# Transformer layer with two attention groups and a gated convolutional feed-forward

A Trainium2 kernel in Tile, and a series of changes to it. Each change is traced through the code, then its result is given.

The kernel runs a list of steps, each with a weight load, an optional weight sum, a split of the weights into F32R high and low parts, matmuls and an optional follow-up generator; the constants `LOAD, SUM, SPLIT = 6, 4, 2` set how many steps ahead the first three are emitted. Weights arrive by DMA in `wraw` tiles (five slots), ACT and DVE split them into `whi` and `wlo`, and PE multiplies them with split token tiles in `hT`. The opening steps transpose and scale `x2` into `hT`; the input projections that follow use seven-product block multiplication on the first eight token tiles, whose combinations `token_sums` builds in `oFox` and stores in `sums`. Generators on `following`, `after`, `running` and `others` interleave the attention heads, norms and evictions with the matmuls. The framework derives the semaphore waits between conflicting accesses from the order in which the code emits them, and gives out tile slots at first writes.

## The inputs

The reference program's inputs, by name, type and shape:

~~~text
x: float32 [1, 256, 2048]
attn_norm: float32 [1, 2048]
w_in: float32 [1, 2048, 6152]
b_forget: float32 [1, 8]
q_norm: float32 [1, 128]
k_norm: float32 [1, 128]
out_norm_fox: float32 [1, 1024]
out_norm_sb: float32 [1, 1024]
w_out: float32 [1, 2048, 2048]
ffn_norm: float32 [1, 2048]
w_up: float32 [1, 2048, 11264]
conv_w: float32 [1, 3, 11264]
conv_b: float32 [1, 11264]
w_down: float32 [1, 5632, 2048]
~~~

## The kernel

This version passes the check below. Parts that the changes do not touch are left out, as marked.

~~~python
from collections import deque
from contextlib import ExitStack
import concourse.bass as bass
import concourse.tile as tile
from concourse import mybir
from concourse._compat import with_exitstack
from concourse.masks import make_identity
F32 = mybir.dt.float32
F32R = mybir.dt.float32r
AF = mybir.ActivationFunctionType
ALU = mybir.AluOpType
AX = mybir.AxisListType
P = 128
D = 2048
S = 256
NT = S // P
KT = D // P
HD = 128
NH = 8
WF = NH * HD
IN_COLS = 6 * WF + NH
DFF = 5632
NFT = DFF // P
EPS = 1e-6
BIG = -1.0e30
QSCALE = HD ** -0.5
C_ID, C_TRI, C_ONE = (P * i for i in range(3))
C_ROW = 3 * P
R_H = 0
C_MF = C_ROW + R_H + NH
C_MS, C_NTRI, C_NONE = (C_MF + P * i for i in range(1, 4))
C_COLS = C_MF + 4 * P
LOAD, SUM, SPLIT = 6, 4, 2
STAGGER = 3
FFN_PARTS = [(f, min(f + 8, NFT)) for f in range(0, NFT, 8)]
# ... lines 36 to 55 left out
):
# ... lines 57 to 66 left out
    const = ctx.enter_context(tc.tile_pool(name="const", bufs=1))
    small = ctx.enter_context(tc.tile_pool(name="small", bufs=2))
    big = ctx.enter_context(tc.tile_pool(name="big", bufs=1))
    wraw = ctx.enter_context(tc.tile_pool(name="wraw", bufs=5))
    whi = ctx.enter_context(tc.tile_pool(name="whi", bufs=3))
    wlo = ctx.enter_context(tc.tile_pool(name="wlo", bufs=3))
    psb = ctx.enter_context(tc.tile_pool(name="psb", bufs=4, space=bass.MemoryType.PSUM))
    psu_ctx = ExitStack()
    psu = psu_ctx.enter_context(tc.tile_pool(name="psu", bufs=1, space=bass.MemoryType.PSUM))
    psa = None
    def f32(t):
        return t.bitcast(F32)
    NC2 = 2 * NFT
    prow = const.tile([50, P], F32, name="prow")
    act.dma_start(prow[:KT, :], attn_norm[0].rearrange("(n p) -> n p", p=P))
    act.preload_act_table_set("natural_log_exp_and_others")
    cs = const.tile([P, C_MF], F32, name="cs")
    bf = const.tile([P, NH], F32, name="bf")
    pcol = const.tile([P, 50], F32, name="pcol")
    ga = const.tile([P, KT], F32, name="ga")
    gq = const.tile([P, 1], F32, name="gq")
    junk = const.tile([P, 512], F32, name="junk")
    ccol = const.tile([P, 4, NC2], F32, name="ccol")
    R2 = const.tile([P, S], F32, name="R2")
    rstd1 = const.tile([P, NT], F32, name="rstd1")
    headR = const.tile([P, NH], F32R, name="headR")
    nrstd1 = const.tile([P, NT], F32, name="nrstd1")
    hT = big.tile([P, KT, 2, S], F32R, name="hT")
    xp = xf.rearrange("(t p) d -> p t d", p=P)
    def region(name):
        c = ExitStack()
        return c, c.enter_context(tc.tile_pool(name=name, bufs=1, side="right"))
    x_ctx, x_pool = region("xa")
    x2 = x_pool.tile([P, NT, D], F32, name="xa")
    def load_x(k, n, queue=nc.sync):
        queue.dma_start(x2[:, :, k * P : (k + n) * P], xp[:, :, k * P : (k + n) * P])
# ... lines 103 to 106 left out
    ones = cs[:, C_ONE : C_ONE + P]
    g_ffn = pcol[:, KT : 2 * KT]
    g_fox, g_sb = pcol[:, 2 * KT : 2 * KT + NH], pcol[:, 2 * KT + NH : 2 * KT + 2 * NH]
    g_q, g_k = pcol[:, 48:49], pcol[:, 49:50]
    actx = ExitStack()
    late = actx.enter_context(tc.tile_pool(name="late", bufs=1))
    at = actx.enter_context(tc.tile_pool(name="at", bufs=1))
    tmp = actx.enter_context(tc.tile_pool(name="tmp", bufs=2))
    def rows_tile(name, which, dtype=F32):
        return late.tile([P, 512], dtype, name=name, tag=f"rows{which}", bufs=4)
    masks = rows_tile("masks", 1)
    def load_parameters():
        r0 = KT
        for src, n in (
            (ffn_norm, KT), (out_norm_fox, NH), (out_norm_sb, NH), (q_norm, 1), (k_norm, 1)
        ):
            nc.sync.dma_start(prow[r0 : r0 + n, :], src[0].rearrange("(n p) -> n p", p=P))
            r0 += n
        nc.sync.dma_start(cs[:, P:], cst[:, P:C_MF])
        nc.sync.dma_start(masks, cst[:, C_MF:])
        nc.sync.dma_start(bf, b_forget.to_broadcast([P, NH]))
    def rsqrt(out_, ss, scale, n, gap=2):
        a = small.tile([P, n], F32, name="rs_a", tag=f"rs_a{n}")
        y = small.tile([P, n], F32, name="rs_y", tag=f"rs_y{n}")
        u = small.tile([P, n], F32, name="rs_u", tag=f"rs_u{n}")
        dve.tensor_scalar(a, ss, scale, EPS, op0=ALU.mult, op1=ALU.add)
        for _ in range(gap):
            yield
        act.activation(y, a, AF.Ln)
        act.activation(y, y, AF.Exp, scale=-0.5)
        dve.tensor_tensor(u, a, y, op=ALU.mult)
        dve.tensor_tensor(u, u, y, op=ALU.mult)
        dve.tensor_scalar(u, u, -0.5, 1.5, op0=ALU.mult, op1=ALU.add)
        dve.tensor_tensor(out_, y, u, op=ALU.mult)
    def columns(dst, rows, n):
        pp = psb.tile([P, 512], F32, name="pp", tag="t")
        nc.tensor.transpose(pp[:, :n], rows, ident[:n, :n])
        dve.tensor_copy(dst, pp[:, :n])
    def transposed(k, n=2):
        ps = psb.tile([P, 2, S], F32, name="ps_x", tag="t")
        for j in range(n):
            for t in range(NT):
                nc.tensor.transpose(
                    ps[:, j, t * P : (t + 1) * P], x2[:, t, (k + j) * P : (k + j + 1) * P], ident
                )
        return ps
    def split_tokens(ps, k, g, n=2):
        for j in range(n):
            i = k + j
            act.activation(hT[:, i, 0, :], ps[:, j, :], AF.Identity, scale=g[:, i : i + 1])
            dve.scalar_tensor_tensor(
                hT[:, i, 1, :], ps[:, j, :], g[:, i : i + 1], f32(hT[:, i, 0, :]),
                op0=ALU.mult, op1=ALU.subtract,
            )
    def squares(ss, c):
        for t in range(NT):
            act.activation(
                junk, x2[:, t, c * 512 : (c + 1) * 512], AF.Square, accum_out=ss[:, t, c : c + 1]
            )
    def token_factors(rstd, ss):
        ssum = small.tile([P, NT], F32, name="ssum", tag="ssum")
        dve.tensor_reduce(ssum, ss, axis=AX.X, op=ALU.add)
        yield from rsqrt(rstd, ssum, 1.0 / D, NT)
    steps, following, after, waiting, running, others = [], [], [], deque(), [], []
    ready = set()
    hooks = {}
    ticks = [0, -STAGGER]
    turn = [0]
    def new_step(load, sums, prepare, matmuls, follow=None):
        steps.append((load, sums, prepare, matmuls, follow))
    def advance(tasks):
        tasks[:] = [g for g in tasks if next(g, g) is not g]
    def tick():
        ticks[0] += 1
        if waiting and ticks[0] - ticks[1] >= STAGGER:
            running.append(waiting.popleft())
            ticks[1] = ticks[0]
        advance(running)
        advance(others)
    def acc_tile(name):
        nonlocal psa
        if psa is None:
            psu_ctx.close()
            psa = ctx.enter_context(
                tc.tile_pool(name="psa", bufs=1, space=bass.MemoryType.PSUM, reuse_waits="tile")
            )
        turn[0] ^= 1
        return psa.tile([P, 2, 512], F32, name=name, tag=f"acc{turn[0]}")
    def bank_tile(name, slot):
        return psu.tile([P, 512], F32, name=name, tag=f"bank{slot}")
    def load(src):
        raw = wraw.tile([P, 2048], F32, name="w_raw", tag="w_raw")
        a, b = src.shape[1:]
        nc.sync.dma_start(raw[:, : a * b].rearrange("p (a b) -> p a b", a=a), src)
        return raw
    def cast(raw, n, copy):
        hi = whi.tile([P, 2048], F32R, name="w_hi", tag="w_hi")
        lo = wlo.tile([P, 2048], F32R, name="w_lo", tag="w_lo")
        copy(hi[:, :n], raw[:, :n])
        return hi, lo
    def split(raw, a, b):
        return subtracted(raw, *cast(raw, a * b, act.copy), a, b)
    def subtracted(raw, hi, lo, a, b):
        n = a * b
        dve.tensor_tensor(lo[:, :n], raw[:, :n], f32(hi[:, :n]), op=ALU.subtract)
        return (
            hi[:, :n].rearrange("p (a b) -> p a b", a=a),
            lo[:, :n].rearrange("p (a b) -> p a b", a=a),
        )
    def rows_of(w, k0, n, c0, cols):
        return w[k0 * P : (k0 + n) * P, c0 : c0 + cols].rearrange("(k p) c -> p k c", p=P)
    def in_three(accs, parts, n, lhs, starts, stops, cut=None, middle=None):
        hi, lo = parts
        order = [(i, l, hi) for i in range(n) for l in range(2)] + [(i, 0, lo) for i in range(n)]
        for j, (i, l, r) in enumerate(order):
            if middle and 2 * j == len(order):
                middle()
            for t, o in enumerate(accs):
                nc.tensor.matmul(
                    o, lhs(i, l, t), r[:, i, :] if cut is None else r[:, i, cut], start=starts and j == 0,
                    stop=stops and j == 3 * n - 1, skip_group_check=len(accs) == 1 and not starts,
                )
    def middle():
        tick()
    def of_half(h, part, t):
        return h[:, part, t * P : (t + 1) * P]
    def of_tokens(k0):
        return lambda i, part, t: of_half(hT[:, k0 + i], part, t)
    def pieces(w, k0, n, c0, cols, matmuls, follow=None):
        mem = {}
        def loads():
            mem["raw"] = load(rows_of(w, k0, n, c0, cols))
        def prepare():
            mem["parts"] = split(mem["raw"], n, cols)
        new_step(loads, None, prepare, lambda: matmuls(mem["parts"]), follow)
    V0 = 2 * WF
    B0 = 3 * WF + NH
    VC = 344
    oFox = late.tile([P, NH, S], F32, name="oFox")
    oSb = []
    ssq = [late.tile([P, S], F32, name=f"ssq{i}") for i in range(2)]
    masksR = at.tile([P, 4 * P], F32R, name="masksR")
    ntri = masksR[:, 2 * P :]
    maskF, maskB = (f32(masksR[:, i * P : (i + 1) * P]).unsqueeze(1).to_broadcast([P, 2, P]) for i in range(2))
    lf = at.tile([P, 4, NT, NH], F32, name="lf")[:, 0]
    chi = at.tile([P, S], F32R, name="chi")
    cR = at.tile([P, 3 * P], F32R, name="cR")
    ss1 = const.tile([P, NT, 4], F32, name="ss1")
    ss2 = const.tile([P, NT, 4], F32, name="ss2")
    def heads_tile(name):
        return at.tile([P, 4, S], F32, name=name, tag="qk", bufs=2)
    def open_outputs():
        if not oSb:
            o = at.tile([P, 4, 2, S], F32R, name="oSb", tag="v")
            oSb.extend(o[:, i] for i in range(4))
    started = {"fox": 0, "sb": 0}
    tile_of = {}
    def opening():
# ... lines 265 to 270 left out
        def piece(i):
            k0, n = starts[i], sizes[i]
            def loads():
                if i == 0:
                    load_x(*x_loads[i])
                mem["raw", i] = load(rows_of(wi, k0, n, V0, 2 * VC))
                if 0 < i < 6:
                    load_x(*x_loads[i])
                if i == 7:
                    load_parameters()
            def tokens():
                if n == 1 and i == 0:
                    columns(ga, prow[:KT, :], KT)
                    ps, mem["ps"] = (transposed(j, 1) for j in range(2))
                    hi, lo = cast(mem["raw", 0], 2 * VC, dve.tensor_copy)
                    split_tokens(ps, 0, ga, 1)
                    mem["parts", 0] = subtracted(mem["raw", 0], hi, lo, 1, 2 * VC)
                elif n == 1:
                    split_tokens(mem["ps"], 1, ga, 1)
                    mem["parts", 1] = split(mem["raw", 1], 1, 2 * VC)
                else:
                    split_tokens(transposed(k0), k0, ga)
                    mem["parts", i] = split(mem["raw", i], 2, 2 * VC)
                if k0 % 4 == 2:
                    squares(ss1, k0 // 4)
                if i == last:
                    ready.add("x")
            def matmuls():
                if i == 0:
                    banks.extend([bank_tile(f"acc_v{t}", 2 * j + t) for t in range(NT)] for j in range(2))
                if n == 1:
                    hi, lo = mem["parts", i]
                    for l, w in ((0, hi), (1, hi), (0, lo)):
                        for j in range(2):
                            for t in range(NT):
                                nc.tensor.matmul(
                                    banks[j][t][:, :VC], of_half(hT[:, k0], l, t),
                                    w[:, 0, j * VC : (j + 1) * VC], start=i == l == 0 and w is hi, stop=False,
                                )
                else:
                    for j in range(2):
                        in_three(
                            [banks[j][t][:, :VC] for t in range(NT)], mem["parts", i], 2, of_tokens(k0),
                            False, i == last, cut=slice(j * VC, (j + 1) * VC),
                        )
                if i + 2 <= last:
                    tokens_of[i + 2]()
            tokens_of.append(tokens)
            def follow():
                v = tile_of["v"] = at.tile([P, NT, WF], F32, name="vA", tag="v")
                for j in range(2):
                    for t in range(NT):
                        act.activation(
                            v[:, t, j * VC : (j + 1) * VC], banks[j][t][:, :VC], AF.Identity,
                            scale=rstd1[:, t : t + 1],
                        )
                    yield
            new_step(loads, None, tokens if i < 2 else None, matmuls, follow if i == last else None)
        tokens_of = []
        for i in range(len(sizes)):
            piece(i)
    opening()
    V_END = len(steps)
    def last_values():
        cell = []
        n_v = WF - 2 * VC
        def piece(kq):
            def matmuls(parts):
                if kq == 0:
                    cell.extend(psb.tile([P, 512], F32, name="acc_v", tag="t") for _ in range(NT))
                in_three([o[:, :VC] for o in cell], parts, 4, of_tokens(4 * kq), kq == 0, kq == 3)
            def follow():
                v = tile_of["v"]
                for t in range(NT):
                    act.activation(
                        v[:, t, 2 * VC :], cell[t][:, :n_v], AF.Identity, scale=rstd1[:, t : t + 1]
                    )
                    dve.scalar_tensor_tensor(
                        lf[:, t, :], cell[t][:, n_v:VC], rstd1[:, t : t + 1], bf, op0=ALU.mult, op1=ALU.add
                    )
                others.append(gates())
                yield
            pieces(wi, 4 * kq, 4, V0 + 2 * VC, VC, matmuls, follow if kq == 3 else None)
        for kq in range(4):
            piece(kq)
    def gates():
        yield
        la = tmp.tile([P, NT, NH], F32, name="la", tag="la", bufs=1)
        act.activation(la, lf, AF.Abs)
        act.activation(la, la, AF.Exp, scale=-1.0)
        act.activation(la, la, AF.Ln, bias=1.0)
        dve.scalar_tensor_tensor(lf, lf, 0.0, la, op0=ALU.min, op1=ALU.subtract)
        lrep = tmp.tile([P, NT, 16, NH], F32, name="lrep", tag="t1")
# ... lines 364 to 367 left out
        pc = psb.tile([P, 512], F32, name="pc", tag="t")
# ... lines 369 to 376 left out
        for c, b in ((0, P), (P, S)):
            dve.tensor_tensor(cR[64:, c : c + b], pc[64:, :b], f32(chi[64:, :b]), op=ALU.subtract)
    last_values()
    T5, S2, S4, T7 = (0, 1), (1, 1), (1, 0), (0, 0)
    sums_cell = []
    def token_sums():
        h = oFox
        raw = oFox.rearrange("p k s -> p (k s)")
        for k in range(0, 8, 2):
            ks = slice(k, k + 2)
            dve.tensor_tensor(h[:, ks], f32(hT[:, ks, 0, :]), f32(hT[:, ks, 1, :]), op=ALU.add)
            yield
        a11, a21, a12, a22 = h[:, :4, :P], h[:, :4, P:], h[:, 4:, :P], h[:, 4:, P:]
        dve.tensor_tensor(a11, a11, a21, op=ALU.subtract)
        yield
        dve.tensor_tensor(a21, a21, a22, op=ALU.subtract)
        yield
        dve.scalar_tensor_tensor(a22, a11, -1.0, a22, op0=ALU.mult, op1=ALU.subtract)
        yield
        dve.tensor_tensor(a12, a12, a22, op=ALU.add)
        while "x" not in ready:
            yield
        x_ctx.close()
        ctx_s, pool = region("sums")
        s = pool.tile([P, 4096 + 16], F32R, name="sums")[:, :4096].rearrange(
            "p (l n i s) -> p l n i s", l=2, n=2, i=4
        )
        sums_cell.extend((ctx_s, s))
        s2 = s.rearrange("p l n i s -> p l (n i s)")
        act.copy(s2[:, 0], raw)
        yield
        dve.tensor_tensor(s2[:, 1], raw, f32(s2[:, 0]), op=ALU.subtract)
    def of_sums(q):
        n, t = q
        return lambda i, p, _: sums_cell[1][:, p, n, i, t * P : (t + 1) * P]
    def of_raw(kb, t):
        return lambda i, p, _: of_half(hT[:, 4 * kb + i], p, t)
    def unit(c_first, c_second, dst, done):
        cols = (c_first, c_second)
        w11, w12, w21, w22 = (rows_of(wi, 4 * h, 4, cols[n], 512) for h in range(2) for n in range(2))
        mem, bank = {}, {}
        slots = dict(zip("acbe", (0, 1, 2, 3) if turn[0] else (2, 3, 0, 1)))
        turn[0] ^= 1
        def r(t, negative=False):
            return (nrstd1 if negative else rstd1)[:, t : t + 1]
        def product(name, new, lhs, weights, load_=(), sums=None, plus=None, follow=None):
            parts = []
            def loads():
                for key, src in load_:
                    mem[key] = load(src)
                if plus is not None:
                    nc.gpsimd.dma_start(
                        mem[weights].rearrange("p (a b) -> p a b", a=4), plus, accum_op=ALU.add
                    )
            def prepare():
                parts.extend(split(mem[weights], 4, 512))
            def matmuls():
                if new:
                    bank[name] = bank_tile(f"bank_{name}", slots[name])
                in_three([bank[name]], parts, 4, lhs, new, True)
            new_step(loads, sums, prepare, matmuls, follow)
        def plain(n, kq, order, follow=None):
            def matmuls(parts):
                for m, (t, name) in enumerate(order):
                    if m:
                        middle()
                    if name not in bank:
                        bank[name] = bank_tile(f"bank_{name}", slots[name])
                    in_three(
                        [bank[name]], parts, 4, lambda i, p, _: of_half(hT[:, 8 + 4 * kq + i], p, t),
                        name == "e" and kq == 0, True,
                    )
            pieces(wi, 8 + 4 * kq, 4, cols[n], 512, matmuls, follow)
        def sum_of(other):
            return lambda: dve.tensor_tensor(mem["11"], mem["11"], mem[other], op=ALU.add) and None
        out = {}
        def evict(name, n, t, negative=False):
            def follow():
                if not out:
                    out.update(dst())
                act.activation(out[n, t], bank[name], AF.Identity, scale=r(t, negative))
                yield
            return follow
        def add(name, n, t, negative=False):
            dve.scalar_tensor_tensor(
                out[n, t], bank[name], r(t, negative), out[n, t], op0=ALU.mult, op1=ALU.add
            )
        def then_add(*what):
            def follow():
                yield
                for w in what:
                    add(*w)
            return follow
        def finish():
            act.activation(out[0, 1], bank["a"], AF.Identity, scale=r(1))
            yield
            add("c", 0, 0)
            others.append(done(out))
        product("a", True, of_raw(0, 0), "11", [("11", w11)], follow=evict("a", 0, 0))
        product("c", True, of_raw(1, 0), "21", [("21", w21)])
        product("b", True, of_sums(T5), "11", [("12", w12)], sum_of("12"), follow=evict("b", 1, 1))
        plain(1, 0, [(1, "e"), (0, "b")])
        product("a", False, of_sums(S2), "11", [("22", w22)], sum_of("22"), follow=evict("a", 1, 0, True))
        plain(1, 1, [(1, "e"), (0, "b")], then_add(("e", 1, 1)))
        product("a", False, of_sums(T7), "12", plus=w22, follow=then_add(("a", 1, 1, True)))
        product("b", False, of_sums(S4), "22", follow=then_add(("b", 1, 0)))
        plain(0, 0, [(0, "c"), (1, "a")])
        product("a", False, of_raw(1, 1), "11", plus=w21)
        plain(0, 1, [(1, "a"), (0, "c")], finish)
    def row_tiles(name, which):
        def make():
            return {(n, t): rows_tile(f"{name}{n}{t}", which) for n in range(2) for t in range(NT)}
        return make
    def to_heads(rows, keys, scales):
        for n in (1, 0):
            dst = tile_of[keys[n]] = heads_tile(keys[n])
            pss = []
            for t in range(NT):
                ps = psb.tile([P, 4, P], F32, name="ps_h", tag="t")
                for h in range(4):
                    nc.tensor.transpose(ps[:, h, :], rows[n, t][:, h * HD : (h + 1) * HD], ident)
                pss.append(ps)
            yield
            for t in range(NT):
                act.activation(dst[:, :, t * P : (t + 1) * P], pss[t], AF.Identity, scale=scales[n])
    def fox_rows(half):
        def done(rows):
            order = [(1, 0), (1, 1), (0, 1), (0, 0)]
            ss = small.tile([P, 4, 4], F32, name="ss", tag="ss")
            rn = small.tile([P, 4, 4], F32, name="rn", tag="rn")
            for m, nt in enumerate(order):
                for h in range(4):
                    act.activation(
                        junk[:, :HD], rows[nt][:, h * HD : (h + 1) * HD], AF.Square,
                        accum_out=ss[:, m, h : h + 1],
                    )
                if m < 3:
                    yield
            flat = "p a b -> p (a b)"
            yield from rsqrt(rn.rearrange(flat), ss.rearrange(flat), 1.0 / HD, 16)
            for m, nt in enumerate(order):
                r3 = rows[nt].rearrange("p (h d) -> p h d", h=4)
                dve.tensor_tensor(r3, r3, rn[:, m, :].unsqueeze(2).to_broadcast([P, 4, HD]), op=ALU.mult)
                if m % 2:
                    yield
            while started["fox"] < 4 * half:
                yield
            yield from to_heads(rows, (f"qA{half}", f"kA{half}"), (gq, g_k))
            for h in range(4 * half, 4 * half + 4):
                waiting.append(fox_head(h, half))
        return done
    def sb_rows(half):
        def done(rows):
            while started["fox"] < NH or started["sb"] < 4 * half:
                yield
            if half:
                yield
                yield
            yield from to_heads(rows, (f"qB{half}", f"kB{half}"), (QSCALE, 1.0))
            ready.add(f"qB{half}")
            if "vB" in ready:
                start_sb(half)
        return done
    def start_sb(half):
        for h in range(4 * half, 4 * half + 4):
            waiting.append(sb_head(h, half))
    def value_rows():
        tile_of["vB"] = row_tiles("vB", 1)()
        return tile_of["vB"]
    def values_done(rows):
        ready.add("vB")
        for half in range(2):
            if f"qB{half}" in ready:
                start_sb(half)
        yield
    def squared(po, group, h):
        if h == 0:
            act.activation(ssq[group], po, AF.Square)
        else:
            sq = tmp.tile([P, S], F32, name="osq", tag="t1")
            act.activation(sq, po, AF.Square)
            return sq
    def fox_head(h, half):
# ... lines 560 to 563 left out
        ps = psb.tile([P, 512], F32, name="ps_s", tag="t")[:, : 3 * P].rearrange("p (a b) -> p a b", a=3)
# ... lines 565 to 573 left out
        nm = small.tile([P, NT], F32, name="nm", tag="nm", bufs=4)
# ... lines 575 to 578 left out
        l = small.tile([P, NT], F32, name="l", tag="l", bufs=4)
        pr = tmp.tile([P, 3, P], F32, name="pr", tag="pr")
# ... lines 581 to 583 left out
        rl = small.tile([P, NT], F32, name="rl", tag="rl", bufs=4)
# ... lines 585 to 589 left out
        pt = psb.tile([P, 512], F32, name="ps_p", tag="t")[:, : 3 * P].rearrange("p (a b) -> p a b", a=3)
# ... lines 591 to 593 left out
        pT = tmp.tile([P, 3, P], F32, name="pT", tag="pT")
        act.copy(pT, pt)
        yield
        po = psb.tile([P, S], F32, name="ps_o", tag="t")
# ... lines 598 to 600 left out
        yield
        act.activation(oFox[:, h, :], po, AF.Identity, scale=g_fox[:, h : h + 1])
        sq = squared(po, 0, h)
        if sq is not None:
            dve.tensor_tensor(ssq[0], ssq[0], sq, op=ALU.add)
    def sb_head(h, half):
        q, k = tile_of[f"qB{half}"][:, h % 4, :], tile_of[f"kB{half}"][:, h % 4, :]
        v = [tile_of["vB"][half, t] for t in range(NT)]
        ps = psb.tile([P, 512], F32, name="ps_z", tag="t")[:, : 3 * P].rearrange("p (a b) -> p a b", a=3)
# ... lines 610 to 618 left out
        e = tmp.tile([P, 3 * P], F32, name="e", tag="pr")
        act.activation(e, zz, AF.Abs)
        act.activation(e, e, AF.Exp, scale=-1.0)
        act.activation(e, e, AF.Ln, bias=1.0)
        dve.scalar_tensor_tensor(e, zz, 0.0, e, op0=ALU.max, op1=ALU.add)
        yield
        yield
        sps = tmp.tile([P, 2, 3 * P], F32R, name="sps", tag="sps")
# ... lines 627 to 635 left out
        w = tmp.tile([P, 3, P], F32, name="w", tag="pT")
        act.activation(w, ps, AF.Exp)
        yield
        po = psb.tile([P, S], F32, name="ps_o", tag="t")
        hs = slice((h % 4) * HD, (h % 4 + 1) * HD)
        mm(po, v[0][:, hs], w[:, 0:2, :].rearrange("p a b -> p (a b)"), start=True, stop=False)
        mm(po[:, P:], v[1][:, hs], w[:, 2, :], start=False, stop=True)
        yield
        open_outputs()
        if h >= 4:
            oSb.append(rows_tile(f"oSb{h}", 0, F32R).rearrange("p (a s) -> p a s", a=2))
        o = oSb[h]
        act.activation(o[:, 0, :], po, AF.Identity, scale=g_sb[:, h : h + 1])
        sq = squared(po, 1, h)
        dve.scalar_tensor_tensor(
            o[:, 1, :], po, g_sb[:, h : h + 1], f32(o[:, 0, :]), op0=ALU.mult, op1=ALU.subtract
        )
        if sq is not None:
            dve.tensor_tensor(ssq[1], ssq[1], sq, op=ALU.add)
    unit(0, WF, row_tiles("rA", 0), fox_rows(0))
    unit(512, WF + 512, row_tiles("rB", 1), fox_rows(1))
    unit(B0, B0 + WF, row_tiles("rC", 0), sb_rows(0))
    unit(B0 + 2 * WF, B0 + 2 * WF + 512, value_rows, values_done)
    D_UNIT = len(steps)
    unit(B0 + 512, B0 + WF + 512, row_tiles("rD", 0), sb_rows(1))
    W_OUT = len(steps)
    fox_cells = [
        hT[:, NH + 4 * p : NH + 4 * p + 4].rearrange("p k a s -> p (k a) s") for p in range(2)
    ]
    def fox_sums():
        h = oFox
        a11, a21, a12, a22 = h[:, :4, :P], h[:, :4, P:], h[:, 4:, :P], h[:, 4:, P:]
        dve.tensor_tensor(a11, a11, a21, op=ALU.subtract)
# ... lines 669 to 677 left out
    def fox_sum(q):
        n, t = q
        ts = slice(t * P, (t + 1) * P)
        return lambda i, p, _: fox_cells[p][:, 4 * n + i, ts]
    def out_unit(c0):
        w11, w12, w21, w22 = (rows_of(wo, 4 * h, 4, c0 + n * 512, 512) for h in range(2) for n in range(2))
        mem, bank = {}, {}
        def product(name, new, lhs, weights, to, load_=(), sums=None, plus=None, negative=False, first=False):
            parts = []
            n, t = to
            def loads():
                for key, src in load_:
                    mem[key] = load(src)
                if plus is not None:
                    nc.gpsimd.dma_start(
                        mem[weights].rearrange("p (a b) -> p a b", a=4), plus, accum_op=ALU.add
                    )
            def prepare():
                parts.extend(split(mem[weights], 4, 512))
            def matmuls():
                if new:
                    bank[name] = bank_tile(f"bank_{name}", 2 + "ab".index(name[0]))
                in_three([bank[name]], parts, 4, lhs, new, True)
                if first:
                    following.append(norm_of_heads(0, rgs[0]))
                    next(following[-1])
            def follow():
                while "rg0" not in ready:
                    yield
                xs = x2[:, t, c0 + n * 512 : c0 + (n + 1) * 512]
                r = (nrg0 if negative else rgs[0])[:, t : t + 1]
                dve.scalar_tensor_tensor(xs, bank[name], r, xs, op0=ALU.mult, op1=ALU.add)
            new_step(loads, sums, prepare, matmuls, follow)
        def sum_of(other):
            return lambda: dve.tensor_tensor(mem["11"], mem["11"], mem[other], op=ALU.add) and None
# ... lines 713 to 719 left out
    def split_fox(h):
        act.copy(hT[:, h : h + 4, 0, :], oFox[:, h : h + 4, :])
        yield
        dve.tensor_tensor(
            hT[:, h : h + 4, 1, :], oFox[:, h : h + 4, :], f32(hT[:, h : h + 4, 0, :]), op=ALU.subtract
        )
    def norm_of_heads(group, rg):
        pg = psb.tile([P, NT], F32, name="pg", tag="t")
        for t in range(NT):
            nc.tensor.matmul(
                pg[:, t : t + 1], ssq[group][:, t * P : (t + 1) * P], ones[:, 0:1],
                start=t == 0, stop=t == NT - 1,
            )
        yield
        yield from rsqrt(rg, pg, 1.0 / WF, NT, 2 - group)
        if group == 0:
            dve.tensor_scalar(nrg0, rg, -1.0, None, op0=ALU.mult)
        ready.add(f"rg{group}")
    rgs = [const.tile([P, NT], F32, name=f"rg{i}") for i in range(2)]
    nrg0 = const.tile([P, NT], F32, name="nrg0")
    rstd2 = const.tile([P, NT], F32, name="rstd2")
    def next_rows(c):
        pairs = [(k, transposed(k)) for k in (4 * c, 4 * c + 2)]
        following.append(rows_split(pairs))
        yield
    def rows_split(pairs):
        for k, ps in pairs:
            split_tokens(ps, k, g_ffn)
            if k < KT - 4:
                yield
    cells = {}
    def out_rows(group, c, kh):
        def matmuls(parts):
# ... lines 753 to 757 left out
            if group == 1 and kh == 1:
                while waiting or running:
                    tick()
            heads = [hT[:, 4 * kh + i] for i in range(4)] if group == 0 else oSb[4 * kh : 4 * kh + 4]
# ... lines 762 to 768 left out
        def follow():
# ... lines 770 to 777 left out
            if group == 1:
# ... lines 779 to 781 left out
                if c == 3:
                    for _ in token_factors(rstd2, ss2):
                        pass
                    for t in range(NT):
                        dg2.append(small.tile([P, P], F32, name="dg", tag="dg"))
# ... lines 787 to 789 left out
    ORDER = [None, (2, 0), None, (2, 1), None, (3, 0), None, None, None, (3, 1), None]
# ... lines 791 to 798 left out
    FFN = len(steps)
    ff = fu = crow = None
    up, tokens = [], []
    def open_feed_forward():
        nonlocal ff, fu, crow
        actx.close()
        ff = ctx.enter_context(tc.tile_pool(name="ff", bufs=2))
        fu = ctx.enter_context(tc.tile_pool(name="fu", bufs=1))
        crow = ff.tile([NC2, 4, P], F32, name="crow", tag="val", bufs=1)
        nc.sync.dma_start(crow[:, :3, :], conv_w[0].rearrange("w (n p) -> n w p", p=P))
        nc.sync.dma_start(crow[:, 3, :], conv_b[0].rearrange("(n p) -> n p", p=P))
        up.extend(fu.tile([P, 2, 2 + S], F32, name=f"up{i}") for i in range(2))
        for u in up:
            dve.memset(u[:, :, 0:2], 0.0)
    def parameters():
        pr = psb.tile([P, S], F32, name="pr", tag="t")
        for t in range(NT):
            nc.tensor.matmul(pr[:, t * P : (t + 1) * P], ones, dg2[t], start=t == 0, stop=t == NT - 1)
        dve.tensor_copy(R2, pr)
        tokens.append(R2)
        pc = psb.tile([P, 4, NC2], F32, name="pcc", tag="t")
        for i in range(4):
            nc.tensor.transpose(pc[:, i, :], crow[:, i, :], ident[:NC2, :NC2])
        dve.tensor_copy(ccol, pc)
    class Part:
        def __init__(self, f_lo, f_hi):
            self.f_lo, self.f_hi = f_lo, f_hi
            self.pairs, self.gates, self.sums = [], [], []
    def convolved(ps, f0, tag, bufs):
        u = up[f0 // 2 % 2 ^ (f0 >= NFT)]
        yield
        t2 = ff.tile([P, 2, S], F32, name="t2", tag="t2")
        act.copy(t2, ps[:, :, S:])
        dve.tensor_tensor(t2, ps[:, :, :S], t2, op=ALU.add)
        R = tokens[0].unsqueeze(1).to_broadcast([P, 2, S])
# ... lines 834 to 836 left out
        a = ff.tile([P, 2, S], F32, name=tag, tag=tag, bufs=bufs)
        taps = [ff.tile([P, 2, S], F32, name="tap", tag="t2") for _ in range(2)]
# ... lines 839 to 854 left out
    def gate_follows(part, ps, f0):
        a = yield from convolved(ps, f0, "gate", 4)
        yield
        act.activation(a, a, AF.Silu)
        part.gates.append(a)
    def val_follows(part, ps, f0):
# ... lines 861 to 864 left out
        g2 = ff.tile([P, 2, 2, S], F32R, name="g2", tag="g2", bufs=7)
# ... lines 866 to 869 left out
        if f0 == part.f_hi - 2 and len(part.pairs) == 4:
# ... lines 871 to 879 left out
            for gs in both:
                s = ff.tile([P, 2, 2, 2, S], F32R, name="s", tag="s")
# ... lines 882 to 893 left out
            def loads():
                mem["raw"] = load(rows_of(wu, 8 * kh, 8, c0, 2 * P))
            def prepare():
                mem["parts"] = split(mem["raw"], 8, 2 * P)
# ... lines 898 to 917 left out
    def added(c, ps, t, op=ALU.add):
        adds[t, c] = adds.get((t, c), 0) + 1
        done = adds[t, c] == (1 if t and c % 1024 == 0 else 2) * (len(FFN_PARTS) - 1) + 1
        last_one = done and (t, c) == (NT - 1, 1024)
        for queue, h, n in ((nc.sync, 0, 256), (act, 256, 256)) if last_one else ((nc.sync, 0, 512),):
            xs = x2[:, t, c + h : c + h + n]
            dve.tensor_tensor(xs, xs, ps[:, h : h + n], op=op)
            if done:
                queue.dma_start(of[t * P : (t + 1) * P, c + h : c + h + n], xs)
        yield
    def down_in_seven(part, c0):
# ... lines 929 to 932 left out
        def of_pairs(h, t):
            return lambda i, p, _: part.pairs[2 * h + i // 2][:, p, i % 2, t * P : (t + 1) * P]
        def of_part_sums(q):
            n, t = q
            return lambda i, p, _: part.sums[i // 2][:, p, n, i % 2, t * P : (t + 1) * P]
        def product(bank, new, lhs, weights, to, op=ALU.add, load_=None, sums=None, plus=None):
            t, h = to
            def loads():
                for name, src in load_ or ():
                    mem[name] = load(src)
                if plus is not None:
                    nc.gpsimd.dma_start(
                        mem[weights].rearrange("p (a b) -> p a b", a=4), plus, accum_op=ALU.add
                    )
            def prepare():
                mem["parts", bank, to] = split(mem[weights], 4, 512)
            def matmuls():
                if new:
                                        mem[bank] = psb.tile([P, 512], F32, name=bank, tag="t")
                in_three([mem[bank]], mem["parts", bank, to], 4, lhs(), new, True)
            new_step(
                loads, sums, prepare, matmuls, lambda: added(c0 + 512 * h, mem[bank], t, op)
            )
        def sum_of(a, b, into):
            def sums():
                dve.tensor_tensor(mem[into], mem[a], mem[b], op=ALU.add)
            return sums
# ... lines 960 to 973 left out
    def down_plain(part, c, final=False):
        n = (part.f_hi - part.f_lo) // 4
        cell = []
        def piece(kh):
            mem = {}
            def loads():
                mem["raw"] = load(rows_of(wd, part.f_lo + 4 * kh, 4, c, 512))
            def prepare():
                mem["parts"] = split(mem["raw"], 4, 512)
            def matmuls():
                if kh == 0 and final:
                    acc = acc_tile("acc")
                    cell.extend(acc[:, t, :] for t in range(NT))
                elif kh == 0:
                    cell.extend(psb.tile([P, 512], F32, name="bank_a", tag="t") for _ in range(NT))
                in_three(
                    cell, mem["parts"], 4,
                    lambda i, p, t: of_half(part.pairs[2 * kh + i // 2][:, :, i % 2], p, t),
                    kh == 0, kh == n - 1,
                )
            def follow():
                for t in range(NT):
                    yield from added(c, cell[t], t)
            new_step(loads, None, prepare, matmuls, follow if kh == n - 1 else None)
        for kh in range(n):
            piece(kh)
            yield
    last = None
    for f_lo, f_hi in FFN_PARTS:
# ... lines 1003 to 1007 left out
        if last is None:
            behind = []
        elif f_hi < NFT:
            behind = [g for c in (0, 1024) for g in [down_in_seven(last, c)] * 7]
        else:
# ... lines 1013 to 1022 left out
    def plainly(c):
        return down_plain(part, c, final=True)
    for c in (None, None, None, 0, None, 512, None, 1536, None, 1024, None):
        next(second if c is None else plainly(c))
    def factors1():
        yield from token_factors(rstd1, ss1)
        dve.tensor_scalar(nrstd1, rstd1, -1.0, None, op0=ALU.mult)
    def head_parameters():
        columns(pcol, prow, 50)
        dve.tensor_copy(headR, cs[:, C_ROW + R_H : C_ROW + R_H + NH])
        dve.tensor_copy(masksR, masks)
        dve.tensor_scalar(gq, g_q, QSCALE, None, op0=ALU.mult)
    def reload_x():
        nonlocal x2
        sums_cell[0].close()
        x2 = ctx.enter_context(tc.tile_pool(name="xb", bufs=1, side="right")).tile([P, NT, D], F32, name="xb")
        for c in range(4):
            load_x(4 * c, 4, nc.gpsimd)
    def begin(task):
        next(task)
        after.append(task)
    hooks[V_END - 3] = lambda: following.append(factors1())
    hooks[V_END - 1] = head_parameters
    hooks[1] = lambda: begin(token_sums())
    hooks[D_UNIT + 7] = reload_x
    hooks[D_UNIT + 8] = lambda: following.append(split_fox(0))
    hooks[D_UNIT + 9] = lambda: following.append(split_fox(4))
    hooks[W_OUT - 1] = lambda: begin(fox_sums())
    hooks[FFN + 1] = parameters
    for n in range(-LOAD, len(steps) + 8):
        def at_step(ahead, what):
            if 0 <= n + ahead < len(steps) and steps[n + ahead][what]:
                return steps[n + ahead][what]()
        if n == FFN:
# ... lines 1057 to 1064 left out
        tick()
        if n in hooks:
            hooks[n]()
        if 0 <= n < len(steps) and steps[n][4]:
            following.append(steps[n][4]())
def _constants():
    import numpy as np
# ... lines 1072 to 1085 left out
_INS = [
# ... lines 1087 to 1089 left out
_OUTS = [((1, S, D), "float32")]
def kernel(**inputs):
# ... lines 1092 to 1100 left out
    for name, a in given.items():
        arrays[f"in_{name}_dram"] = a
        args.append(nc.dram_tensor(f"in_{name}_dram", a.shape, _mybir.dt.from_np(a.dtype), kind="ExternalInput").ap())
    for i, (shape, dtype) in enumerate(_OUTS):
        dt = _mybir.dt.from_np(_np.dtype(dtype))
        args.append(nc.dram_tensor(f"out_{i}_dram", shape, dt, kind="ExternalOutput").ap())
# ... lines 1107 to 1112 left out
~~~

## The check

Each version is built for the chip and then run in the instruction-level simulator with its race detector on. The run must end, and the outputs must be finite and agree with the reference within bounds. A version can fail by a data race (a PSUM bank conflict among them), a semaphore race, a deadlock, NaN or inf, wrong values, a read of memory that it has not written, or a refusal by the build. The simulator fills memory that was never written with NaN and refuses most reads of bytes that still belong to an earlier tile. Tile gives a tile its slot at its first write; tiles of one tag take their slots in the order in which the code first writes them, while other ready work may be reordered; a deadlock over slots is found when the kernel is built.

## Change 1, to the kernel above

~~~diff
--- before.py
+++ after.py
@@ -150,9 +150,11 @@
                     ps[:, j, t * P : (t + 1) * P], x2[:, t, (k + j) * P : (k + j + 1) * P], ident
                 )
         return ps
-    def split_tokens(ps, k, g, n=2):
+    def split_tokens(ps, k, g, n=2, whole=False):
         for j in range(n):
             i = k + j
+            if whole and i < KT // 2:
+                act.activation(oFox[:, i, :], ps[:, j, :], AF.Identity, scale=g[:, i : i + 1])
             act.activation(hT[:, i, 0, :], ps[:, j, :], AF.Identity, scale=g[:, i : i + 1])
             dve.scalar_tensor_tensor(
                 hT[:, i, 1, :], ps[:, j, :], g[:, i : i + 1], f32(hT[:, i, 0, :]),
@@ -283,13 +285,13 @@
                     columns(ga, prow[:KT, :], KT)
                     ps, mem["ps"] = (transposed(j, 1) for j in range(2))
                     hi, lo = cast(mem["raw", 0], 2 * VC, dve.tensor_copy)
-                    split_tokens(ps, 0, ga, 1)
+                    split_tokens(ps, 0, ga, 1, True)
                     mem["parts", 0] = subtracted(mem["raw", 0], hi, lo, 1, 2 * VC)
                 elif n == 1:
-                    split_tokens(mem["ps"], 1, ga, 1)
+                    split_tokens(mem["ps"], 1, ga, 1, True)
                     mem["parts", 1] = split(mem["raw", 1], 1, 2 * VC)
                 else:
-                    split_tokens(transposed(k0), k0, ga)
+                    split_tokens(transposed(k0), k0, ga, 2, True)
                     mem["parts", i] = split(mem["raw", i], 2, 2 * VC)
                 if k0 % 4 == 2:
                     squares(ss1, k0 // 4)
@@ -382,17 +384,11 @@
     def token_sums():
         h = oFox
         raw = oFox.rearrange("p k s -> p (k s)")
-        for k in range(0, 8, 2):
-            ks = slice(k, k + 2)
-            dve.tensor_tensor(h[:, ks], f32(hT[:, ks, 0, :]), f32(hT[:, ks, 1, :]), op=ALU.add)
-            yield
         a11, a21, a12, a22 = h[:, :4, :P], h[:, :4, P:], h[:, 4:, :P], h[:, 4:, P:]
         dve.tensor_tensor(a11, a11, a21, op=ALU.subtract)
-        yield
         dve.tensor_tensor(a21, a21, a22, op=ALU.subtract)
         yield
         dve.scalar_tensor_tensor(a22, a11, -1.0, a22, op0=ALU.mult, op1=ALU.subtract)
-        yield
         dve.tensor_tensor(a12, a12, a22, op=ALU.add)
         while "x" not in ready:
             yield
@@ -1043,7 +1039,7 @@
         after.append(task)
     hooks[V_END - 3] = lambda: following.append(factors1())
     hooks[V_END - 1] = head_parameters
-    hooks[1] = lambda: begin(token_sums())
+    hooks[V_END] = lambda: begin(token_sums())
     hooks[D_UNIT + 7] = reload_x
     hooks[D_UNIT + 8] = lambda: following.append(split_fox(0))
     hooks[D_UNIT + 9] = lambda: following.append(split_fox(4))
~~~

The change has split_tokens write the first eight scaled token tiles straight from PSUM into oFox, drops the hT additions from token_sums, and starts that task at V_END. Two things are to be checked: whether all eight oFox tiles are written before token_sums reads or overwrites them, and whether the sums tile is filled before the first matmul that reads it through of_sums.

`split_tokens` writes `oFox[:, i, :]` for every `i < KT // 2`, tiles 0 to 7. Opening pieces 0 and 1 carry one tile each and later ones two, so these tiles belong to pieces 0 to 4. Piece 4's `tokens` is called by `tokens_of[i + 2]()` in piece 2's `matmuls`. The hook at `V_END` comes behind every opening piece, so all eight writes precede the first subtraction in code, and the recorded dependencies make DVE wait for ACT. The later `split_tokens(ps, k, g_ffn)` leaves `whole` False.

Inside `token_sums`, the first turn emits both subtractions, so `a22` is read before its own update. The last opening piece has already added `"x"`, so the second turn emits `a22` and `a12`, closes `x_ctx`, extends `sums_cell` and copies the high part; the third writes `s2[:, 1]`. Four `last_values` steps and two products come before `of_sums(T5)`, which puts its matmuls at step `V_END + 6`. Two resumptions therefore have five whole passes of the main loop between, and `sums` is complete when PE reads it.

Verdict: it passes the check.

Result: the version passed the check.

## Change 2, on top of change 1

~~~diff
--- before.py
+++ after.py
@@ -1039,7 +1039,7 @@
         after.append(task)
     hooks[V_END - 3] = lambda: following.append(factors1())
     hooks[V_END - 1] = head_parameters
-    hooks[V_END] = lambda: begin(token_sums())
+    hooks[1] = lambda: begin(token_sums())
     hooks[D_UNIT + 7] = reload_x
     hooks[D_UNIT + 8] = lambda: following.append(split_fox(0))
     hooks[D_UNIT + 9] = lambda: following.append(split_fox(4))
~~~

The change starts token_sums at step 1 instead of step V_END, while oFox is still filled by split_tokens in the opening steps. Two things are to be checked: whether every oFox tile behind a11, a21 and a22 is written before the first two subtractions are emitted, and whether no split_tokens write to oFox comes after a subtraction on the same tile.

`tokens_of[i + 2]()` is called at the end of `matmuls` of opening piece `i`. Pieces 0 and 1 carry tiles 0 and 1, piece 2 carries tiles 2 and 3, piece 3 tiles 4 and 5, piece 4 tiles 6 and 7. In pass 1 the newest call is `tokens_of[3]()`, so `oFox` holds tiles 0 to 5. The hook at 1 calls `begin`, whose `next(task)` emits everything up to the first `yield`, which is both subtractions. The first uses `a11` and `a21`, tiles 0 to 3, all written. The second reads `a22 = h[:, 4:, P:]`, tiles 4 to 7, and the second halves of tiles 6 and 7 have never been written.

Tiles 6 and 7 get their `act.activation(oFox[:, i, :], ...)` in pass 2, from piece 2's `matmuls`. In code that write follows the subtraction that reads those tiles, so the dependency recorded makes the write wait for the read, never the reverse. DVE therefore reads unwritten `oFox` bytes, and a chip would fold stale data into `a21`.

Verdict: it reads memory that it has not written, or goes out of bounds.

Result: the version read memory that it had not written, or went out of bounds.

~~~text
RuntimeError: Attempt to read data for sbuf tensor oFox_114 (id: 21) accessed memory that's partially uninitialized
~~~

## Change 3, to the kernel above

This one passes the check and is taken as given; later changes start from it.

~~~diff
--- before.py
+++ after.py
@@ -467,6 +467,14 @@
                 for w in what:
                     add(*w)
             return follow
+        def early_columns():
+            act.activation(out[0, 1], bank["g"], AF.Identity, scale=r(1))
+            yield
+            add("c", 0, 0)
+        def add_last():
+            add("a", 0, 1)
+            others.append(done(out))
+            yield
         def finish():
             act.activation(out[0, 1], bank["a"], AF.Identity, scale=r(1))
             yield
~~~

## Change 4, on top of change 3

~~~diff
--- before.py
+++ after.py
@@ -380,19 +380,15 @@
     T5, S2, S4, T7 = (0, 1), (1, 1), (1, 0), (0, 0)
     sums_cell = []
     def token_sums():
-        h = oFox
-        raw = oFox.rearrange("p k s -> p (k s)")
-        for k in range(0, 8, 2):
-            ks = slice(k, k + 2)
-            dve.tensor_tensor(h[:, ks], f32(hT[:, ks, 0, :]), f32(hT[:, ks, 1, :]), op=ALU.add)
-            yield
+        raw = wraw.tile([P, 2048], F32, name="h_sum", tag="w_raw")
+        h = raw.rearrange("p (k s) -> p k s", k=8)
+        dve.tensor_tensor(h, f32(hT[:, :8, 0, :]), f32(hT[:, :8, 1, :]), op=ALU.add)
+        yield
         a11, a21, a12, a22 = h[:, :4, :P], h[:, :4, P:], h[:, 4:, :P], h[:, 4:, P:]
         dve.tensor_tensor(a11, a11, a21, op=ALU.subtract)
-        yield
         dve.tensor_tensor(a21, a21, a22, op=ALU.subtract)
         yield
         dve.scalar_tensor_tensor(a22, a11, -1.0, a22, op0=ALU.mult, op1=ALU.subtract)
-        yield
         dve.tensor_tensor(a12, a12, a22, op=ALU.add)
         while "x" not in ready:
             yield
@@ -411,7 +407,7 @@
         return lambda i, p, _: sums_cell[1][:, p, n, i, t * P : (t + 1) * P]
     def of_raw(kb, t):
         return lambda i, p, _: of_half(hT[:, 4 * kb + i], p, t)
-    def unit(c_first, c_second, dst, done):
+    def unit(c_first, c_second, dst, done, late_sums=False):
         cols = (c_first, c_second)
         w11, w12, w21, w22 = (rows_of(wi, 4 * h, 4, cols[n], 512) for h in range(2) for n in range(2))
         mem, bank = {}, {}
@@ -440,11 +436,13 @@
                 for m, (t, name) in enumerate(order):
                     if m:
                         middle()
-                    if name not in bank:
+                    if name not in bank and name == "g":
+                        bank[name] = psb.tile([P, 512], F32, name="bank_g", tag="t")
+                    elif name not in bank:
                         bank[name] = bank_tile(f"bank_{name}", slots[name])
                     in_three(
                         [bank[name]], parts, 4, lambda i, p, _: of_half(hT[:, 8 + 4 * kq + i], p, t),
-                        name == "e" and kq == 0, True,
+                        kq == 0 and (name in "eg" or late_sums and name == "c"), True,
                     )
             pieces(wi, 8 + 4 * kq, 4, cols[n], 512, matmuls, follow)
         def sum_of(other):
@@ -482,12 +480,18 @@
             others.append(done(out))
         product("a", True, of_raw(0, 0), "11", [("11", w11)], follow=evict("a", 0, 0))
         product("c", True, of_raw(1, 0), "21", [("21", w21)])
+        if late_sums:
+            plain(0, 0, [(0, "c"), (1, "g")])
+            plain(0, 1, [(0, "c"), (1, "g")], early_columns)
         product("b", True, of_sums(T5), "11", [("12", w12)], sum_of("12"), follow=evict("b", 1, 1))
         plain(1, 0, [(1, "e"), (0, "b")])
         product("a", False, of_sums(S2), "11", [("22", w22)], sum_of("22"), follow=evict("a", 1, 0, True))
         plain(1, 1, [(1, "e"), (0, "b")], then_add(("e", 1, 1)))
         product("a", False, of_sums(T7), "12", plus=w22, follow=then_add(("a", 1, 1, True)))
         product("b", False, of_sums(S4), "22", follow=then_add(("b", 1, 0)))
+        if late_sums:
+            product("a", False, of_raw(1, 1), "11", plus=w21, follow=add_last)
+            return
         plain(0, 0, [(0, "c"), (1, "a")])
         product("a", False, of_raw(1, 1), "11", plus=w21)
         plain(0, 1, [(1, "a"), (0, "c")], finish)
@@ -660,7 +664,7 @@
         )
         if sq is not None:
             dve.tensor_tensor(ssq[1], ssq[1], sq, op=ALU.add)
-    unit(0, WF, row_tiles("rA", 0), fox_rows(0))
+    unit(0, WF, row_tiles("rA", 0), fox_rows(0), True)
     unit(512, WF + 512, row_tiles("rB", 1), fox_rows(1))
     unit(B0, B0 + WF, row_tiles("rC", 0), sb_rows(0))
     unit(B0 + 2 * WF, B0 + 2 * WF + 512, value_rows, values_done)
@@ -1051,7 +1055,7 @@
         after.append(task)
     hooks[V_END - 3] = lambda: following.append(factors1())
     hooks[V_END - 1] = head_parameters
-    hooks[1] = lambda: begin(token_sums())
+    hooks[V_END + 3] = lambda: begin(token_sums())
     hooks[D_UNIT + 7] = reload_x
     hooks[D_UNIT + 8] = lambda: following.append(split_fox(0))
     hooks[D_UNIT + 9] = lambda: following.append(split_fox(4))
~~~

The change moves token_sums into a wraw tile, starts it at V_END + 3, and reorders the first unit so that both first-column plain pieces precede the sum products. Two things are to be checked: whether bank c still holds the of_raw(1, 0) product after plain(0, 0) with its start flag, and whether h_sum obtains a w_raw slot without waiting on work that needs h_sum.

Step `V_END + 5` opens bank c with `product("c", True, of_raw(1, 0), "21")`. The next step, `plain(0, 0, ...)`, meets `late_sums and name == "c"` with `kq == 0`, so `in_three` sets `start` on bank c again and overwrites that product. `out[0, 0]` loses a term, but this shows only in a run.

`h_sum` shares tag `"w_raw"`, `bufs=5`. With `LOAD, SUM, SPLIT = 6, 4, 2`, the hook at `V_END + 3` finds loads emitted through step `V_END + 9` and splits through `V_END + 5`. Five tiles still have readers to come: `"11"`, both first-column `plain` pieces, `"12"` and `plain(1, 0)`. Each needs the DVE subtraction in `subtracted`, and `"11"` and `"12"` also the addition of `sum_of("12")`, all emitted behind `h_sum`'s `dve.tensor_tensor`. The Trainium skill's page "PSUM — Partial Sum Buffer" states that the VectorE queue is strict FIFO. With the DVE work kept in code order, the addition waits for a slot, and all five releases wait behind the addition. The circle closes while the kernel is being built, before any value exists.

Verdict: it deadlocks.

Result: the version deadlocked.

~~~text
DeadlockException: Deadlock detected!
Tile h_sum_641 (needed by I-642, InstTensorTensor from kernel.py::385) is waiting for a slot of tag 'w_raw' of pool 'wraw' (bufs=5); all of that tag's slots are held by w_raw_445, w_raw_523, w_raw_555, w_raw_585, w_raw_615.
If the tiles on a line above must be live at the same time, raise bufs= for their tag or give some of them another tag.
  line 1119, in kernel: with _tile.TileContext(nc) as tc:
~~~
